# A change to a kernel

A Trainium2 kernel in raw Bass for eight cores. Each change is traced through the code before it is run; then its result is given, and at the end why.

## The inputs

From the reference program:

~~~python
D_MODEL = 1024
BATCH = 8
SEQ = 2048
DEPTH = 4
GRID_W = 64
CTX_LEN = 256
HEAD_DIM = 64
MIX_HALF = D_MODEL // 2
N_Q_HEADS = MIX_HALF // HEAD_DIM
KV_GROUP = 4
N_KV_HEADS = N_Q_HEADS // KV_GROUP
WINDOW = 128
ATTN_BLOCK = 128
AX_DIM = HEAD_DIM // 2
ROPE_BASE = 10000.0
POOL_WIDTH = MIX_HALF
POOL_WINDOWS = (2, 4, 8, 16)
N_POOL_GROUPS = len(POOL_WINDOWS)
POOL_GROUP = POOL_WIDTH // N_POOL_GROUPS
CONV_WIDTH = 31
MLP_HIDDEN = 4 * D_MODEL
Q_WIDTH = N_Q_HEADS * HEAD_DIM
KV_WIDTH = N_KV_HEADS * HEAD_DIM
IN_WIDTH = POOL_WIDTH + Q_WIDTH + 2 * KV_WIDTH
N_EVEN = (DEPTH + 1) // 2
N_ODD = DEPTH // 2
NORM_EPS = 1e-6
NEG_LOGIT = -1e30
kernel_name = 'hybrid_pool_swa_conformer_dit'
def setup_inputs(seed: int = 0) -> dict:
    key = jax.random.key(seed)
    ks = jax.random.split(key, 24)
    f32 = jnp.float32
    D = D_MODEL
    def nrm(k, shape, s):
        return jax.random.normal(k, shape, f32) * s
    return {
        'x': nrm(ks[0], (BATCH, SEQ, D), 1.0),
        'c': nrm(ks[1], (BATCH, D), 1.0),
        'ctx': nrm(ks[2], (BATCH, CTX_LEN, D), 1.0),
        'c_ctx': nrm(ks[3], (D,), 1.0),
        'w_mod': nrm(ks[4], (DEPTH, D, 6 * D), 0.5 * D ** -0.5),
        'b_mod': nrm(ks[5], (DEPTH, 6 * D), 0.02),
        'norm1_g': 1.0 + nrm(ks[6], (DEPTH, D), 0.02),
        'norm2_g': 1.0 + nrm(ks[7], (DEPTH, D), 0.02),
        'mix_w_in': nrm(ks[8], (N_EVEN, D, IN_WIDTH), D ** -0.5),
        'pool_w': nrm(ks[9], (N_EVEN, N_POOL_GROUPS, POOL_GROUP, POOL_GROUP), POOL_GROUP ** -0.5),
        'pool_scale': 1.0 + nrm(ks[10], (N_EVEN, POOL_WIDTH), 0.02),
        'attn_sink': nrm(ks[11], (N_EVEN, N_Q_HEADS), 0.5),
        'mix_w_out': nrm(ks[12], (N_EVEN, POOL_WIDTH + Q_WIDTH, D), (POOL_WIDTH + Q_WIDTH) ** -0.5),
        'conv_w_pw1': nrm(ks[13], (N_ODD, D, 2 * D), D ** -0.5),
        'conv_w_dw': nrm(ks[14], (N_ODD, CONV_WIDTH, D), CONV_WIDTH ** -0.5),
        'conv_b_dw': nrm(ks[15], (N_ODD, D), 0.02),
        'conv_ln_g': 1.0 + nrm(ks[16], (N_ODD, D), 0.02),
        'conv_ln_b': nrm(ks[17], (N_ODD, D), 0.02),
        'conv_w_pw2': nrm(ks[18], (N_ODD, D, D), D ** -0.5),
        'mlp_w1': nrm(ks[19], (DEPTH, D, MLP_HIDDEN), D ** -0.5),
        'mlp_w2': nrm(ks[20], (DEPTH, MLP_HIDDEN, D), MLP_HIDDEN ** -0.5),
        'final_g': 1.0 + nrm(ks[21], (D,), 0.02),
    }
~~~

## The kernel

This version passes the check below. Parts that the changes do not touch are left out, as marked.

~~~python
import numpy as np
from contextlib import ExitStack
import concourse.bass as bass
import concourse.mybir as mybir
from concourse.bass_utils import run_bass_kernel_spmd
F32 = mybir.dt.float32
BF16 = mybir.dt.bfloat16
ALU = mybir.AluOpType
AF = mybir.ActivationFunctionType
D = 1024
S = 2048
L = 256
NT = S + L
DEPTH = 4
EVB = -300
# ... lines 16 to 19 left out
CONVW = 31
HALF = 15
GL = 32
GC = GL + S + 64
GW = GC + L + 32
# ... lines 25 to 32 left out
class Sched:
# ... lines 34 to 38 left out
            self.E[n] = Eng(n, stack.enter_context(nc.semaphore("s_" + n)))
# ... lines 40 to 47 left out
    def _deps(self, eng, reads, writes):
        deps = {}
        def add(e, c):
# ... lines 51 to 80 left out
            eng.q.append(("wait", e.sem, c))
# ... lines 82 to 192 left out
        self.parts = parts
        self.size = size
        self.view = view
        self.slot = None
# ... lines 197 to 202 left out
    def k(self, i=0):
        return (self, i)
    def keys(self):
        return [(self, i) for i in range(self.parts)]
# ... lines 207 to 282 left out
class Rec:
# ... lines 284 to 291 left out
    def add(self, eng, emit, reads, writes, cost, dma=None, table=None, bias=0, soft=(), hold=(), pieces=1):
# ... lines 293 to 298 left out
        o.cost = cost
        o.dma = dma
        o.pieces = pieces
# ... lines 302 to 321 left out
        for s_ in soft:
# ... lines 323 to 388 left out
    def schedule(self):
# ... lines 390 to 474 left out
        while done < len(ops) or ev:
# ... lines 476 to 531 left out
            for o in batch:
                if o is None:
                    continue
                if type(o) is list:
                    for vb in o[0].bufs:
                        vb.left -= 1
                        if vb.left == 0:
                            for j in range(vb.size):
                                vb.pool.free[vb.slot + j] = True
# ... lines 541 to 546 left out
                if type(o) is tuple and len(o) == 3:
                    dqs[0 if o[0].eng == "sp" else 1].append(o)
# ... lines 549 to 558 left out
                for s_ in o.succ:
                    s_.npred -= 1
                    lat = LATPE if (o.eng != "pe" and s_.eng == "pe") else 0.0
                    s_.ready = max(s_.ready, now + lat)
                    if s_.npred == 0:
                        seq += 1
                        if s_.ready <= now + 1e-9:
                            for vb in s_.bufs:
                                vb.hot = True
                            heap_push(ready[s_.eng], (s_.prio, s_.i))
# ... lines 569 to 576 stand in the diff
    return GL + t0 if t0 < S else GC + t0 - S
def build(info=None):
    due = None
    best = None
    for _ in range(PASSES):
        got = {}
        _build(got, due, True)
        if best is None or got["total"] < best[0]:
            best = (got["total"], due)
        due = got["due"]
    return _build(info, best[1], False)
def _build(info, due, dry):
    nc = bass.Bass("TRN2", target_bir_lowering=False, dynamic_dma_scratch_size=4096)
    dt_in = {}
    def din(name, shape):
        dt_in[name] = nc.dram_tensor(name, list(shape), F32, kind="ExternalInput").ap()
        return dt_in[name]
    xp = din("xp", [128, 8 * NT])
    vecd = din("vecp", [128, sum(n for _, n in VEC_LAYOUT)])
    w_mod = din("w_mod", [DEPTH * 12, 128, 4096])
    w_kv = din("w_kv", [2, 128, 2048])
    w_q = din("w_q", [2, 128, 4096])
    w_u = din("w_u", [2, 128, 4096])
# ... lines 600 to 614 stand in the diff
        X = [SB("X%d" % t, [128, 8, TN[t]], F32) for t in range(5)]
        H = [SB("H%d" % t, [128, 8, TN[t]], BF16) for t in range(5)]
        WR = [SB("wr%d" % i, [128, 4096], BF16) for i in range(NSLOT)]
        nvec = sum(n for _, n in VEC_LAYOUT)
        VEC = SB("VEC", [128, nvec], F32)
        MODV2 = [SB("MODV%d" % i, [128, 96], F32) for i in range(2)]
        AB2 = [SB("AB%d" % i, [128, 64], F32) for i in range(2)]
        SC = SB("SC", [128, 16], BF16)
# ... lines 623 to 633 stand in the diff
        CMEAN = CONSTB[:, 544:672]
        CSQ = CONSTB[:, 672:800]
        voff = {}
        o_ = 0
        for nm, n in VEC_LAYOUT:
            voff[nm] = o_
            o_ += n
        def vec(nm, a, b):
            return VEC[:, voff[nm] + a: voff[nm] + b]
# ... lines 643 to 649 left out
        class Layout:
            def __init__(self, top=False):
                self.lo = 0
                self.hi = ARENA_W - GLOBAL_W
                self.top = top
                self.mine = []
            def pool(self, name, count, words, reserve=1, strict=False):
                slots = []
                for _ in range(count):
                    if self.top:
                        self.hi -= words
                        slots.append((self.hi, self.hi + words))
                    else:
                        slots.append((self.lo, self.lo + words))
                        self.lo += words
                assert self.lo <= self.hi, ("arena", name, self.lo, self.hi)
                p = Pool(name, slots, min(reserve, count - 1), strict)
                for i, (a, b) in enumerate(slots):
                    for (q, j, c, d) in arena_live:
                        if c < b and a < d and q not in self.mine:
                            p.blockers[i].append((q, j))
                for i, (a, b) in enumerate(slots):
                    arena_live.append((p, i, a, b))
                self.mine.append(p)
                R.pools.append(p)
                return p
        GLOBAL_W = 0
        NF, NB = 6, 3
# ... lines 678 to 680 left out
        f_p = gl.pool("f", NF, 512, 1)
# ... lines 682 to 687 left out
        def buf(pool, name, view, parts=1):
            return VBuf(pool, name, parts, 1, view)
# ... lines 690 to 741 left out
        def c_dve(n, kind="tt"):
            if kind == "stt":
                return (n + 124) / 960.0
            if kind == "2x":
                return (n / 2 + 66) / 960.0
            return (n + 66) / 960.0
        def ACT(func, f, reads, writes, n, ptr=0, soft=(), bias=0):
            tab = {"Exp": "exp", "Ln": "exp", "Sigmoid": "sig", "Silu": "silu", "Tanh": "silu"}.get(func)
            fn = {"Exp": AF.Exp, "Ln": AF.Ln, "Silu": AF.Silu, "Tanh": AF.Tanh, "Copy": AF.Copy, "Sigmoid": AF.Sigmoid,
                  "Identity": AF.Identity, "Square": AF.Square, "Relu": AF.Relu}[func]
            def emit(Sd):
                out, in_, kw = f()
                Sd.op("act", "activation", (out, in_, fn), kw, phys(reads), phys(writes))
            return R.add("act", emit, reads, writes, c_act(n, ptr), table=tab, soft=soft, bias=bias)
        def DVE(meth, f, reads, writes, cost, eng="dve", bias=0, hold=()):
            def emit(Sd):
                Sd.op(eng, meth, f(), None, phys(reads), phys(writes))
            return R.add(eng, emit, reads, writes, cost, bias=bias, hold=hold)
        def PE(f, reads, writes, cost, bias=0, hold=(), dst=()):
            def emit(Sd):
                lst = f()
                n_ = len(lst)
                for i_, (out, lhsT, rhs, st_, sp_, rd, wr) in enumerate(lst):
                    Sd.mm(out, lhsT, rhs, st_, sp_, phys(rd), phys(wr), i_ == n_ - 1)
            return R.add("pe", emit, reads, writes, cost, bias=bias, hold=hold, soft=R.after(dst))
        def DMA(q, chan, f, reads, writes, nbytes, cost=None, soft=(), bias=0, pieces=1):
            def emit(Sd):
                ch = chan() if callable(chan) else chan
                Sd.dmas(q, Sd.chan(ch), f(), phys(reads), phys(writes))
            return R.add(q, emit, reads, writes, cost if cost is not None else (0.55 if q == "pool" else 0.4), dma=nbytes, soft=soft, bias=bias, pieces=pieces)
        MMC = 0.2157
        def slab(src, cols=4096):
            vb = VBuf(wpool, "w", 1, 1, "w")
            step = cols // WSPLIT
            DMA("pool", lambda: "w%d" % vb.slot, lambda: [(vb.ap[:, i * step:(i + 1) * step], src[:, i * step:(i + 1) * step]) for i in range(WSPLIT)],
                [], vb.keys(), 128 * cols * 4, cost=0.52 * WSPLIT, pieces=WSPLIT)
            return vb
        def hk(t):
            return [k for c in range(8) for k in hc_(t, c)]
        def hc_(t, c):
            return [("H", t, c)] if c < 4 else [("H", t, c, b) for b in range(TN[t] // 128)]
        def hq(t, nl):
            return [("H", t, c, nl) for c in range(4, 8)]
# ... lines 785 to 791 stand in the diff
        ACT("Silu", lambda: (SC[:, :], vec("cvec", 0, 16), {}), VK, [("sc",)], 16)
        def load_x(t, after=()):
            DMA("sp", "x%d" % t, lambda: [(X[t][:, :, :], xp[:, 8 * T0[t]:8 * (T0[t] + TN[t])].rearrange("p (c n) -> p c n", c=8))],
                list(after), [("X", t, c) for c in range(8)], 128 * 8 * TN[t] * 4)
        def mod_slab(l, j, bias=0):
            lb = l % 2
            w = slab(w_mod[l * 12 + j])
            pb = ps("pmod")
            def f():
                lst = []
                wv = w.ap.rearrange("p (k n) -> p k n", k=8)
                for jj in range(4):
                    for k in range(8):
                        lst.append((pb.ap[:, jj * 2:jj * 2 + 2], wv[:, k, jj * 128:(jj + 1) * 128], SC[:, k * 2:k * 2 + 2], k == 0, k == 7,
                                    w.keys() + [("sc",)], pb.keys()))
                return lst
            PE(f, w.keys() + [("sc",)], pb.keys(), 32 * 0.025)
            mv = MODV2[lb][:, :].rearrange("p (j s) -> p j s", s=2)
            bm = vec("bmod", l * 48, (l + 1) * 48)
            DVE("tensor_tensor", lambda: (mv[:, 4 * j:4 * j + 4, :], pb.ap[:, 0:8].rearrange("p (j s) -> p j s", s=2),
                                          bm[:, 4 * j:4 * j + 4].unsqueeze(2).broadcast_to([128, 4, 2]), ALU.add),
                pb.keys() + VK, [("modv", lb, j)], 0.2)
            nrm = {3: 0, 9: 1}.get(j)
            if nrm is not None:
                g = vec("n1g" if nrm == 0 else "n2g", l * 8, (l + 1) * 8)
# ... lines 817 to 821 left out
                sh = mv[:, (3 * nrm) * 8:(3 * nrm + 1) * 8, :]
                for s_ in range(2):
                    DVE("scalar_tensor_tensor", lambda s_=s_: (ab[:, nrm, 0, :, s_], scv[:, :, s_], 1.0, g, ALU.add, ALU.mult),
# ... lines 825 to 829 left out
        def gate(l, which, c, s_):
            q = ((3 * which + 2) * 8 + c) * 2 + s_
            return MODV2[l % 2][:, q:q + 1]
# ... lines 833 to 836 left out
        def rstd_chain(pa, n, comb, func_out):
            pass
        def norm(t, l, nrm):
            n = TN[t]
            s_ = 1 if t == 4 else 0
            for c2 in range(4):
                ACT("Square", lambda c2=c2: (H[t][:, 2 * c2:2 * c2 + 2, :], X[t][:, 2 * c2:2 * c2 + 2, :], {}),
                    [("X", t, 2 * c2), ("X", t, 2 * c2 + 1)], hc_(t, 2 * c2) + hc_(t, 2 * c2 + 1), 2 * n)
            pa = ps("pst", parts=4, zone=1)
            def f():
                return [(pa.ap[32 * (c % 4):32 * (c % 4) + 32, 0:n], ONES[:, :], H[t][:, c, :], c < 4, c >= 4,
                         hc_(t, c) + [("ones",)], [pa.k(c % 4)]) for c in range(8)]
            PE(f, hk(t) + [("ones",)], pa.keys(), 0.55 * n / 512)
            hi = buf(b_p, "hi", "bf")
            s2 = buf(b_p, "s2", "bf")
            ACT("Copy", lambda: (hi.ap[:, 0:n], pa.ap[:, 0:n], {}), pa.keys(), hi.keys(), n, bias=EVB)
            DVE("scalar_tensor_tensor", lambda: (s2.ap[:, 0:n], hi.ap[:, 0:n], vec("negm", 0, 1), pa.ap[:, 0:n], ALU.mult, ALU.add),
                hi.keys() + pa.keys() + VK, s2.keys(), c_dve(n, "stt"), bias=EVB)
            pb = ps("prs")
            PE(lambda: [(pb.ap[:, 0:n], COMB, s2.ap[:, 0:n], True, True, s2.keys() + CK, pb.keys())], s2.keys() + CK, pb.keys(), MMC * n / 512)
            rst = buf(f_p, "rst", "f")
            ACT("Ln", lambda: (rst.ap[:, 0:n], pb.ap[:, 0:n], {"bias": EPST[:, 0:1], "scale": 1.0}), pb.keys() + [("eps",)], rst.keys(), n, 1)
            ACT("Exp", lambda: (rst.ap[:, 0:n], rst.ap[:, 0:n], {"scale": -0.5}), rst.keys(), rst.keys(), n)
            for c in range(8):
                tm = buf(f_p, "tmp", "f")
                if l is None:
                    DVE("scalar_tensor_tensor", lambda c=c, tm=tm: (tm.ap[:, 0:n], X[t][:, c, :], vec("fing", c, c + 1), rst.ap[:, 0:n], ALU.mult, ALU.mult),
                        [("X", t, c)] + rst.keys() + VK, tm.keys(), c_dve(n, "stt"))
                    DMA("sp", lambda tm=tm: "o%d" % tm.slot, lambda c=c, tm=tm: [(outp[:, 8 * T0[t] + c * n:8 * T0[t] + (c + 1) * n], tm.ap[:, 0:n])],
                        tm.keys(), [("out", t, c)], 128 * n * 4)
                else:
                    DVE("scalar_tensor_tensor", lambda c=c, tm=tm: (tm.ap[:, 0:n], X[t][:, c, :], abv(l, nrm, 0, c, s_), rst.ap[:, 0:n], ALU.mult, ALU.mult),
# ... lines 869 to 875 stand in the diff
                pb = ps("po")
                sl = slabs_[oc // 4]
                def f(oc=oc, pb=pb, sl=sl):
                    wv = sl.ap.rearrange("p (k n) -> p k n", k=8)
# ... lines 880 to 886 stand in the diff
            hid_p = lay.pool("hid", 3, 1024)
            last_l = l == DEPTH - 1
            for e_ in range(8):
                wa = slab(w1[l * 8 + e_])
                wb = slab(w2[l * 8 + e_])
                hids = {}
                def stage1(t):
                    n = TN[t]
                    hb = buf(hid_p, "hid", "bf", parts=4)
                    hids[t] = hb
                    for hc in range(4):
                        pb = ps("ph")
                        def f(hc=hc, pb=pb, wa=wa):
                            wv = wa.ap.rearrange("p (k n) -> p k n", k=8)
                            return [(pb.ap[:, 0:n], wv[:, k, hc * 128:(hc + 1) * 128], H[t][:, k, :], k == 0, k == 7,
                                     wa.keys() + hc_(t, k), pb.keys()) for k in range(8)]
                        r = buf(f_p, "rb", "f")
                        PE(f, wa.keys() + hk(t), pb.keys(), 8 * MMC * n / 512, hold=[hb, r])
                        ACT("Relu", lambda pb=pb, r=r: (r.ap[:, 0:n], pb.ap[:, 0:n], {}), pb.keys(), r.keys(), n, bias=EVB)
                        DVE("tensor_tensor", lambda hc=hc, r=r: (hb.ap[:, hc * 512:hc * 512 + n], r.ap[:, 0:n], r.ap[:, 0:n], ALU.mult),
                            r.keys(), [hb.k(hc)], c_dve(n), bias=EVB)
                def stage2(t):
                    n = TN[t]
                    s_ = 1 if t == 4 else 0
                    hb = hids[t]
                    for oc in range(8):
                        pb = ps("pm")
                        def f(oc=oc, pb=pb, wb=wb):
                            wv = wb.ap.rearrange("p (k n) -> p k n", k=4)
                            return [(pb.ap[:, 0:n], wv[:, kk, oc * 128:(oc + 1) * 128], hb.ap[:, kk * 512:kk * 512 + n], kk == 0, kk == 3,
                                     wb.keys() + [hb.k(kk)], pb.keys()) for kk in range(4)]
                        PE(f, wb.keys() + hb.keys(), pb.keys(), 4 * MMC * n / 512)
                        DVE("scalar_tensor_tensor", lambda oc=oc, pb=pb: (X[t][:, oc, :], pb.ap[:, 0:n], gate(l, 1, oc, s_), X[t][:, oc, :], ALU.mult, ALU.add),
# ... lines 920 to 936 left out
        def even_mixer(l, upd, pre=None):
            i2 = l // 2
            lay = Layout()
# ... lines 940 to 980 left out
            def proj(t, full):
# ... lines 982 to 997 left out
                for b in range(nb):
                    pv = ps("pv")
# ... lines 1000 to 1005 left out
                    def fu(b=b, pu=pu, pv=pv):
                        wv = kv.ap[:, 0:2048].rearrange("p (k n) -> p k n", k=8)
                        wuv = wu.ap.rearrange("p (k n) -> p k n", k=8)
                        lst = []
# ... lines 1010 to 1015 left out
                    rd = hk(t) + kv.keys() + (wu.keys() if full else [])
# ... lines 1017 to 1089 left out
            def poolmix(t):
# ... lines 1091 to 1094 left out
                for g4 in range(4):
                    pdd = ps("pdd")
                    def f(g4=g4, pdd=pdd):
                        lst = []
# ... lines 1099 to 1133 left out
            if first:
# ... lines 1135 to 1137 left out
                load_x(3, [("X", 1, 0)])
# ... lines 1139 to 1141 left out
            wo = [slab(w_out[i2 * 2]), slab(w_out[i2 * 2 + 1])]
# ... lines 1143 to 1158 left out
            poolmix(3)
            if upd:
                out(4)
            out(0)
            att(2)
            out(1)
            att(3)
            out(2)
            out(3)
# ... lines 1168 to 1188 stand in the diff
                n = TN[t]
                for c in range(8):
                    cc = c % 2
                    sl = P1[c // 2]
                    pa = ps("pa")
                    pg = ps("pg")
                    sg = buf(f_p, "sig", "f")
                    g = buf(c_p, "gst", "bf")
                    for (colo, pb) in ((256 + cc * 128, pg), (cc * 128, pa)):
                        def f(colo=colo, pb=pb, sl=sl):
                            wv = sl.ap.rearrange("p (k n) -> p k n", k=8)
                            return [(pb.ap[:, 0:n], wv[:, k, colo:colo + 128], H[t][:, k, :], k == 0, k == 7,
# ... lines 1201 to 1210 stand in the diff
                if t == 4:
# ... lines 1212 to 1252 stand in the diff
                DVE("scalar_tensor_tensor", lambda: (s2.ap[:, 0:n], hi.ap[:, 0:n], vec("negm", 0, 1), pst.ap[:, 0:n], ALU.mult, ALU.add),
                    hi.keys() + pst.keys() + VK, s2.keys(), c_dve(n, "stt"), bias=EVB)
                pm = ps("pmean")
                pq = ps("psq")
                PE(lambda: [(pm.ap[:, 0:n], CMEAN, s2.ap[:, 0:n], True, True, s2.keys() + CK, pm.keys()),
                            (pq.ap[:, 0:n], CSQ, s2.ap[:, 0:n], True, True, s2.keys() + CK, pq.keys())],
                   s2.keys() + CK, pm.keys() + pq.keys(), 2 * MMC * n / 512)
                m = buf(f_p, "mean", "f")
                v = buf(f_p, "var", "f")
                ACT("Copy", lambda: (m.ap[:, 0:n], pm.ap[:, 0:n], {}), pm.keys(), m.keys(), n, bias=EVB)
                DVE("tensor_tensor", lambda: (v.ap[:, 0:n], m.ap[:, 0:n], m.ap[:, 0:n], ALU.mult), m.keys(), v.keys(), c_dve(n), bias=EVB)
                DVE("scalar_tensor_tensor", lambda: (v.ap[:, 0:n], v.ap[:, 0:n], -1.0, pq.ap[:, 0:n], ALU.mult, ALU.add), v.keys() + pq.keys(), v.keys(), c_dve(n, "stt"), bias=EVB)
                DVE("tensor_scalar_max", lambda: (v.ap[:, 0:n], v.ap[:, 0:n], 0.0), v.keys(), v.keys(), c_dve(n, "2x"), bias=EVB)
                ACT("Ln", lambda: (v.ap[:, 0:n], v.ap[:, 0:n], {"bias": EPST[:, 0:1], "scale": 1.0}), v.keys() + [("eps",)], v.keys(), n, 1)
# ... lines 1267 to 1276 stand in the diff
                yfs = []
                for c in range(8):
# ... lines 1279 to 1285 stand in the diff
                glu(4)
            glu(0)
            for c in range(8):
                build_dg(c)
            if has4:
                dwln(4)
            glu(1)
            dwln(0)
# ... lines 1294 to 1296 left out
            W2 = [slab(pw2[i2 * 2]), slab(pw2[i2 * 2 + 1])]
# ... lines 1298 to 1305 left out
        ORD = [4, 0, 1, 2, 3]
        load_x(4)
        mod_slab(0, 0)
        mod_slab(0, 1)
        load_x(0, [("modv", 0, 1)])
        mod_slab(0, 2)
        mod_slab(0, 3)
        norm(4, 0, 0)
        norm(0, 0, 0)
# ... lines 1315 to 1322 stand in the diff
        for l in range(DEPTH):
            upd = l < 2
            tiles = ORD if upd else ORD[1:]
            if l % 2 == 0:
                even_mixer(l, upd, pre0 if l == 0 else None)
            else:
                conv_mixer(l, tiles)
            if l == 0:
                gpad()
            mlp(l, tiles, None)
# ... lines 1333 to 1345 left out
        for o in order:
            for (vb, s_) in o.allocs:
                vb.slot = s_
                bind(Sd, vb)
            o.emit(Sd)
        for nm, ch in Sd.chans.items():
            if nm[0] == "o":
                Sd.E["sp"].q.append(("wait", ch.sem, ch.count))
        with nc.Block() as block:
            Sd.flush(block)
    return nc
def _chunkT(v):
# ... lines 1358 to 1364 stand in the diff
    for g, w in enumerate((2, 4, 8, 16)):
        lo = np.clip(t - w // 2, 0, Sx)
        hi = np.clip(t + w - w // 2, 0, Sx)
        cntv = (hi - lo).astype(np.float32)
        M = np.zeros((Sx, Sx), np.float32)
        for to in range(Sx):
            M[lo[to]:hi[to], to] = np.float32(1.0) / cntv[to]
            M[to, to] -= 1.0
# ... lines 1373 to 1378 left out
    bands = np.ascontiguousarray(bands.reshape(20, 128, 128).transpose(1, 0, 2).reshape(128, 20 * 128))
    j = np.arange(128)[:, None]
    q = np.arange(128)[None, :]
    m0 = (j >= q).astype(np.float32)
    m1 = (j <= q).astype(np.float32)
    masks = np.concatenate([m0, m1], axis=1)
    inv = (10000.0 ** (-np.arange(0, 32, 2, dtype=np.float32) / np.float32(32))).astype(np.float32)
    tt = np.arange(S)
    row = (tt // 64).astype(np.float32)
    col = (tt % 64).astype(np.float32)
    rc = np.ones((128, NT), np.float32)
    rs = np.zeros((128, NT), np.float32)
    for p in range(128):
# ... lines 1392 to 1395 left out
        rc[p, :S] = np.cos(ang.astype(np.float32))
        sn = np.sin(ang.astype(np.float32))
        rs[p, :S] = -sn if r < 16 else sn
    pidx = np.arange(128)
    dd = pidx % 64
    pp = (pidx // 64) * 64 + (dd // 32) * 32 + np.where(dd % 32 < 16, dd % 32 + 16, dd % 32 - 16)
    perm = np.zeros((128, 128), np.float32)
    perm[pp, pidx] = 1.0
    rs = np.ascontiguousarray(rs[pp, :])
# ... lines 1405 to 1413 stand in the diff
    w = np.asarray(w, np.float32)
    return w.reshape(nk, 128, ncol).transpose(1, 0, 2).reshape(128, nk * ncol)
def _prep_shared(inp):
    f = lambda a: np.ascontiguousarray(np.asarray(a, np.float32))
    sh = {}
    wm = f(inp["w_mod"])
    sh["w_mod"] = np.stack([_rows(wm[l][:, j * 512:(j + 1) * 512], 8, 512) for l in range(DEPTH) for j in range(12)])
    sh["bmod"] = np.concatenate([_chunkT(inp["b_mod"][l]) for l in range(DEPTH)], axis=1)
    sh["n1g"] = np.concatenate([_chunkT(inp["norm1_g"][l]) for l in range(DEPTH)], axis=1)
    sh["n2g"] = np.concatenate([_chunkT(inp["norm2_g"][l]) for l in range(DEPTH)], axis=1)
    d = np.arange(64)
    kcols = np.concatenate([1024 + g * 64 + d for g in range(2)])
    vcols = np.arange(1152, 1280)
    qcols = np.concatenate([np.concatenate([512 + (g * 4 + c) * 64 + d for g in range(2)]) for c in range(4)])
    wi = f(inp["mix_w_in"])
    kvc = np.concatenate([kcols, vcols])
    sh["w_kv"] = np.stack([_rows(wi[i][:, kvc], 8, 256) for i in range(2)])
    sh["w_q"] = np.stack([_rows(wi[i][:, qcols], 8, 512) for i in range(2)])
    sh["w_u"] = np.stack([_rows(wi[i][:, 0:512], 8, 512) for i in range(2)])
    pw = f(inp["pool_w"])
    sh["pool_w"] = np.stack([pw[i].transpose(1, 0, 2).reshape(128, 512) for i in range(2)])
    sh["pscale"] = np.concatenate([_chunkT(inp["pool_scale"][i]) for i in range(2)], axis=1)
    p = np.arange(128)
    sh["sinkc"] = np.concatenate([np.stack([np.asarray(inp["attn_sink"], np.float32)[i][(p // 64) * 4 + c] for c in range(4)], axis=1)
                                  for i in range(2)], axis=1).astype(np.float32)
    arows = np.concatenate([np.concatenate([512 + (g * 4 + c) * 64 + d for g in range(2)]) for c in range(4)])
    rows = np.concatenate([np.arange(512), arows])
    wo = f(inp["mix_w_out"])[:, rows, :]
# ... lines 1442 to 1456 stand in the diff
    m2 = f(inp["mlp_w2"])
    sh["w1"] = np.stack([_rows(m1[l][:, e * 512:(e + 1) * 512], 8, 512) for l in range(DEPTH) for e in range(8)])
    sh["w2"] = np.stack([_rows(m2[l][e * 512:(e + 1) * 512, :], 4, 1024) for l in range(DEPTH) for e in range(8)])
    sh["fing"] = _chunkT(inp["final_g"])
    constb, bands, rope, negm = _consts()
    sh["bands"] = bands
    sh["constb"] = constb
    sh["ropet"] = rope
    sh["negm"] = negm
    return {k: np.ascontiguousarray(v, dtype=np.float32) for k, v in sh.items()}
def _pack_vec(sh, cv):
    m = {k: v for k, v in sh.items() if k not in [nm for nm, _ in VEC_LAYOUT]}
    m["vecp"] = np.ascontiguousarray(np.concatenate([cv if nm == "cvec" else sh[nm] for nm, _ in VEC_LAYOUT], axis=1), dtype=np.float32)
    return m
def run(inputs, cores=8):
    x = np.asarray(inputs["x"], np.float32)
    ctx = np.asarray(inputs["ctx"], np.float32)
    c = np.asarray(inputs["c"], np.float32)
    c_ctx = np.asarray(inputs["c_ctx"], np.float32)
    sh = _prep_shared(inputs)
    in_maps = []
    for b in range(cores):
        cv = np.stack([_chunkT(c[b]), _chunkT(c_ctx)], axis=2).reshape(128, 16)
        m = _pack_vec(sh, cv)
        xt = np.concatenate([x[b].T, ctx[b].T], axis=1)
        m["xp"] = np.ascontiguousarray(np.concatenate([_rows(xt[:, T0[t]:T0[t] + TN[t]], 8, TN[t]) for t in range(5)], axis=1))
# ... lines 1483 to 1486 left out
    for r in res.results:
        o = np.asarray(r["outp"]).reshape(128, 4, 8, 512)
        outs.append(np.ascontiguousarray(o.transpose(1, 3, 2, 0).reshape(S, D)))
    return np.stack(outs, axis=0).astype(np.float32)
def kernel(**inputs):
    return run(inputs)
~~~

## The check

Each version is built for the chip and then run in the instruction-level simulator with its race detector on. The run must end, and the outputs must be finite and agree with the reference within bounds. A version can fail by a data race, a semaphore race, a deadlock, NaN or inf, wrong values, a read of memory that it has not written, or a refusal by the build. The simulator fills memory that was never written with NaN and refuses most reads of bytes that still belong to an earlier tile.

## Change 1, to the kernel above

~~~diff
--- before.py
+++ after.py
@@ -569,8 +569,8 @@
                         else:
                             heap_push(ev, (s_.ready, seq, (s_,)))
         return order, now, busy
-VEC_LAYOUT = [("n1g", 32), ("n2g", 32), ("bmod", 192), ("pscale", 8), ("sinkc", 8), ("bdw", 16),
-              ("lng", 16), ("lnb", 16), ("fing", 8), ("cvec", 16), ("negm", 1)]
+VEC_LAYOUT = [("n1g", 32), ("n2g", 32), ("bmod", 192), ("pscale", 8), ("sinkc", 8), ("bdw", 32),
+              ("lng", 32), ("lnb", 32), ("fing", 8), ("cvec", 16), ("negm", 1)]
 TN = [512, 512, 512, 512, 256]
 T0 = [0, 512, 1024, 1536, 2048]
 def gcol(t0):
@@ -600,15 +600,16 @@
     pool_w = din("pool_w", [2, 128, 512])
     w_out = din("w_out", [4, 128, 4096])
     pw1 = din("pw1", [8, 128, 4096])
-    dwT = din("dwT", [128, 512])
+    dwT = din("dwT", [128, 1024])
     pw2 = din("pw2", [4, 128, 4096])
     w1 = din("w1", [DEPTH * 8, 128, 4096])
     w2 = din("w2", [DEPTH * 8, 128, 4096])
-    constd = din("constb", [128, 800])
+    constd = din("constb", [128, 864])
     bandd = din("bands", [128, 2560])
     ropet = din("ropet", [128, 2 * S])
     outp = nc.dram_tensor("outp", [128, 8 * S], F32, kind="ExternalOutput").ap()
-    gscr = nc.dram_tensor("gscr", [D, GW], BF16).ap()
+    gscr = nc.dram_tensor("gscr", [8, 2, 128, GW // 2], BF16).ap()
+    tscr = nc.dram_tensor("tscr", [5, 8, 65536], BF16).ap()
     with ExitStack() as st:
         def SB(name, shape, dt):
             return st.enter_context(nc.sbuf_tensor(name, shape, dt))
@@ -623,11 +624,12 @@
         ONES = SB("ONES", [128, 32], BF16)
         ONE1 = SB("ONE1", [128, 64], BF16)
         EPST = SB("EPST", [128, 1], F32)
-        CONSTB = SB("CONSTB", [128, 800], BF16)
-        ARENA_W = 17200
+        CONSTB = SB("CONSTB", [128, 864], BF16)
+        ARENA_W = 17120
         ART = SB("ARENA", [128, ARENA_W], F32)
         PSB = st.enter_context(nc.psum_tensor("ps", [128, 4096], F32))
-        IDB = CONSTB[:, 0:32]
+        IDB = CONSTB[:, 0:16]
+        EVOD = [CONSTB[:, 800:832], CONSTB[:, 832:864]]
         MSK = CONSTB[:, 32:288].rearrange("p (a b) -> p a b", a=2)
         PRM = CONSTB[:, 288:416]
         COMB = CONSTB[:, 416:544]
@@ -785,7 +787,7 @@
         VK = [("vec",)]
         CK = [("const",)]
         DMA("sp", "const", lambda: [(VEC[:, :], vecd)], [], VK, 128 * nvec * 4)
-        DMA("pool", "constb", lambda: [(CONSTB[:, :], constd)], [], CK, 128 * 800 * 4)
+        DMA("pool", "constb", lambda: [(CONSTB[:, :], constd)], [], CK, 128 * 864 * 4)
         DVE("memset", lambda: (ONES[:, :], 1.0 / 1024.0), [], [("ones",)], 0.1)
         DVE("memset", lambda: (ONE1[:, :], 1.0), [], [("one1",)], 0.1)
         DVE("memset", lambda: (EPST[:, :], EPS), [], [("eps",)], 0.1)
@@ -869,7 +871,7 @@
                         [("X", t, c)] + rst.keys() + abkeys(l, nrm, s_), tm.keys(), c_dve(n, "stt"))
                     ACT("Identity", lambda c=c, tm=tm: (H[t][:, c, :], tm.ap[:, 0:n], {"bias": abv(l, nrm, 1, c, s_), "scale": 1.0}),
                         tm.keys() + abkeys(l, nrm, s_), hc_(t, c), n, 1)
-        def proj_out(slabs_, t, l):
+        def proj_out(slabs_, t, l, split=False):
             n = TN[t]
             s_ = 1 if t == 4 else 0
             for oc in range(8):
@@ -880,7 +882,13 @@
                     return [(pb.ap[:, 0:n], wv[:, k, (oc % 4) * 128:(oc % 4 + 1) * 128], H[t][:, k, :], k == 0, k == 7,
                              sl.keys() + hc_(t, k), pb.keys()) for k in range(8)]
                 PE(f, sl.keys() + hk(t), pb.keys(), 8 * MMC * n / 512)
-                DVE("scalar_tensor_tensor", lambda oc=oc, pb=pb: (X[t][:, oc, :], pb.ap[:, 0:n], gate(l, 0, oc, s_), X[t][:, oc, :], ALU.mult, ALU.add),
+                def fx(oc=oc, pb=pb):
+                    xv, pv = X[t][:, oc, :], pb.ap[:, 0:n]
+                    if split:
+                        xv = xv.rearrange("q (n p) -> q p n", p=2)
+                        pv = pv.rearrange("q (p n) -> q p n", p=2)
+                    return (xv, pv, gate(l, 0, oc, s_), xv, ALU.mult, ALU.add)
+                DVE("scalar_tensor_tensor", fx,
                     pb.keys() + gkeys(l, 0) + [("X", t, oc)], [("X", t, oc)], c_dve(n, "stt"), bias=EVB)
         def mlp(l, tiles, hook):
             lay = Layout(top=True)
@@ -1168,21 +1176,20 @@
         def conv_mixer(l, tiles):
             i2 = l // 2
             lay = Layout()
-            GRW = 540
+            GRW = 268
             NG = 3
             y_p = lay.pool("y", 8, 512, 7, True)
-            dwt_p = lay.pool("dwt", 1, 256)
-            c_p = lay.pool("c", 6, 256, 5, True)
-            grep_p = lay.pool("grep", NG, 2 * GRW)
+            c_p = lay.pool("c", 7, 256, 6, True)
+            grep_p = lay.pool("grep", NG, 4 * GRW)
             dgw_p = lay.pool("dgw", 8, 512)
-            dwt = buf(dwt_p, "dwt", "f")
-            DMA("sp", "dwt", lambda: [(dwt.ap[:, 0:256], dwT[:, i2 * 256:(i2 + 1) * 256])], [], dwt.keys(), 128 * 256 * 4)
+            dwt = buf(f_p, "dwt", "f")
+            DMA("sp", "dwt", lambda: [(dwt.ap[:, 0:512], dwT[:, i2 * 512:(i2 + 1) * 512])], [], dwt.keys(), 128 * 512 * 4)
             dg = [buf(dgw_p, "dgw", "bf") for _ in range(8)]
             def build_dg(c):
                 def f():
                     d4 = dwt.ap.rearrange("p (c x) -> p c x", c=8)
-                    return (dg[c].ap.rearrange("p (x m) -> p x m", m=32), IDB.unsqueeze(1).broadcast_to([128, 32, 32]),
-                            d4[:, c, :].unsqueeze(2).broadcast_to([128, 32, 32]), ALU.mult)
+                    return (dg[c].ap.rearrange("p (x m h) -> p x m h", m=16, h=2), IDB.unsqueeze(1).unsqueeze(3).broadcast_to([128, 32, 16, 2]),
+                            d4[:, c, :].rearrange("p (x h) -> p x h", h=2).unsqueeze(2).broadcast_to([128, 32, 16, 2]), ALU.mult)
                 DVE("tensor_tensor", f, CK + dwt.keys(), dg[c].keys(), 1.15)
             P1 = [slab(pw1[i2 * 4 + i]) for i in range(4)]
             def glu(t):
@@ -1201,10 +1208,14 @@
                                      sl.keys() + hc_(t, k), pb.keys()) for k in range(8)]
                         PE(f, sl.keys() + hk(t), pb.keys(), 8 * MMC * n / 512, hold=[sg, g])
                     ACT("Tanh", lambda sg=sg, pg=pg: (sg.ap[:, 0:n], pg.ap[:, 0:n], {"scale": 0.5}), pg.keys(), sg.keys(), n, bias=EVB)
-                    DVE("scalar_tensor_tensor", lambda sg=sg, pa=pa, g=g: (g.ap[:, 0:n], sg.ap[:, 0:n], 1.0, pa.ap[:, 0:n], ALU.add, ALU.mult),
+                    DVE("scalar_tensor_tensor", lambda sg=sg, pa=pa, g=g: (g.ap[:, 0:n].rearrange("q (p n) -> q n p", p=2), sg.ap[:, 0:n].rearrange("q (n p) -> q n p", p=2), 1.0,
+                                                                              pa.ap[:, 0:n].rearrange("q (n p) -> q n p", p=2), ALU.add, ALU.mult),
                         pa.keys() + sg.keys(), g.keys(), c_dve(n, "stt"), bias=EVB)
-                    DMA("sp", lambda g=g: "g%d" % g.slot, lambda c=c, g=g: [(gscr[c * 128:(c + 1) * 128, gcol(T0[t]):gcol(T0[t]) + n], g.ap[:, 0:n])],
+                    DMA("sp", lambda g=g: "g%d" % g.slot, lambda c=c, g=g: [(bass.AP(tensor=gscr.tensor, offset=c * 256 * (GW // 2) + gcol(T0[t]) // 2 - 1,
+                                                                                    ap=[[GW // 2, 128], [128 * (GW // 2) + 1, 2], [1, n // 2]]),
+                                                                            g.ap[:, 0:n].rearrange("q (p n) -> q p n", p=2))],
                         g.keys(), [("Gd", c, t)], 128 * n * 2)
+            before = {tiles[i + 1]: tiles[i] for i in range(len(tiles) - 1)}
             def chunk(t, c, pst, ys, yfs):
                 n = TN[t]
                 gr = buf(grep_p, "grep", "bf")
@@ -1212,41 +1223,43 @@
                     rd = [("Gd", c, 4)]
                 else:
                     rd = [("Gd", c, tj) for tj in range(max(0, t - 1), min(3, t + 1) + 1)]
-                w = n + 28
-                q0 = gcol(T0[t]) - HALF
+                nh = n // 2
+                w = nh + 12
                 def fl():
-                    gv = gr.ap.rearrange("p (j x) -> p j x", j=4)
-                    return [(gv[32 * s4:32 * s4 + 32, :, 0:w],
-                             gscr[c * 128:(c + 1) * 128, q0 + s4:q0 + s4 + w].rearrange("(j m) t -> m j t", j=4)) for s4 in range(4)]
-                DMA("sp", lambda: "gr%d" % gr.slot, fl, rd + [("gpad",)], gr.keys(), 128 * 4 * w * 2, cost=1.85, pieces=4)
+                    gv = gr.ap.rearrange("p (j x) -> p j x", j=8)
+                    e0 = (gcol(T0[t]) - HALF - 1) // 2
+                    return [(gv[32 * a:32 * a + 32, :, 0:w],
+                             gscr[c, :, :, e0 + a:e0 + a + w].rearrange("h (m j) t -> (h m) j t", j=8)) for a in range(4)]
+                DMA("sp", lambda: "gr%d" % gr.slot, fl, rd + [("gpad",)], gr.keys(), 128 * 8 * w * 2, cost=1.85, pieces=4)
                 py = ps("py", parts=1)
                 def f():
-                    gv = gr.ap.rearrange("p (j x) -> p j x", j=4)
-                    d4 = dg[c].ap.rearrange("p (j r m) -> p j r m", j=4, m=32)
+                    gv = gr.ap.rearrange("p (j x) -> p j x", j=8)
+                    d4 = dg[c].ap.rearrange("p (j r m) -> p j r m", j=8, m=32)
                     lst = []
-                    for r in range(8):
-                        for j in range(4):
-                            lst.append((py.ap[32 * j:32 * j + 32, 0:n], d4[:, j, r, :], gv[:, j, 4 * r:4 * r + n], r == 0, r == 7,
-                                        dg[c].keys() + gr.keys(), py.keys()))
+                    for x in range(2):
+                        for r in range(4):
+                            for j in range(4):
+                                lst.append((py.ap[32 * j:32 * j + 32, x * nh:(x + 1) * nh], d4[:, 4 * x + j, r, :], gv[:, 4 * x + j, 4 * r:4 * r + nh], r == 0, r == 3,
+                                            dg[c].keys() + gr.keys(), py.keys()))
                     return lst
-                y = buf(y_p, "y", "f")
-                PE(f, dg[c].keys() + gr.keys(), py.keys(), 8 * 0.216 * n / 512)
+                y = buf(y_p, "y", "f", parts=2)
+                PE(f, dg[c].keys() + gr.keys(), py.keys(), max(0.87 * n / 512, 0.8))
                 yf = buf(c_p, "ybf", "bf")
                 yq = buf(c_p, "ysq", "bf")
-                bd = vec("bdw", i2 * 8 + c, i2 * 8 + c + 1)
-                ACT("Identity", lambda: (y.ap[:, 0:n], py.ap[:, 0:n], {"bias": bd, "scale": 1.0}), py.keys() + VK, y.keys(), n, 1, bias=EVB)
+                for x in range(2):
+                    bd = vec("bdw", (i2 * 8 + c) * 2 + x, (i2 * 8 + c) * 2 + x + 1)
+                    ACT("Identity", lambda x=x, bd=bd: (y.ap[:, x * nh:(x + 1) * nh], py.ap[:, x * nh:(x + 1) * nh], {"bias": bd, "scale": 1.0}), py.keys() + VK, [y.k(x)], nh, 1, bias=EVB)
                 ACT("Square", lambda: (yq.ap[:, 0:n], y.ap[:, 0:n], {}), y.keys(), yq.keys(), n)
                 DVE("tensor_copy", lambda: (yf.ap[:, 0:n], y.ap[:, 0:n]), y.keys(), yf.keys(), c_dve(n, "2x"))
                 ys.append(y)
                 yfs.append((yf, yq))
-                if c % 2 == 1:
-                    (f0, q0_), (f1, q1_) = yfs[c - 1], yfs[c]
-                    def fst():
-                        return [(pst.ap[32 * i:32 * i + 32, 0:n], ONES[:, :], b_.ap[:, 0:n], c == 1, c == 7,
-                                 [("ones",)] + b_.keys(), [pst.k(i)]) for i, b_ in enumerate((f0, q0_, f1, q1_))]
-                    PE(fst, [("ones",)] + f0.keys() + q0_.keys() + f1.keys() + q1_.keys(), pst.keys(), 0.23 * n / 512)
+                def fst():
+                    return [(pst.ap[32 * i:32 * i + 32, 0:nh], EVOD[i % 2], b_.ap[:, x * nh:(x + 1) * nh], c == 0 and x == 0, c == 7 and x == 1,
+                             CK + b_.keys(), [pst.k(i)]) for x in range(2) for i, b_ in enumerate((yf, yf, yq, yq))]
+                PE(fst, CK + yf.keys() + yq.keys(), pst.keys(), 0.23 * n / 512)
             def ln(t, pst, ys):
-                n = TN[t]
+                nt = TN[t]
+                n = nt // 2
                 hi = buf(b_p, "hi", "bf")
                 s2 = buf(b_p, "s2", "bf")
                 ACT("Copy", lambda: (hi.ap[:, 0:n], pst.ap[:, 0:n], {}), pst.keys(), hi.keys(), n, bias=EVB)
@@ -1267,10 +1280,21 @@
                 ACT("Exp", lambda: (v.ap[:, 0:n], v.ap[:, 0:n], {"scale": -0.5}), v.keys(), v.keys(), n)
                 for c in range(8):
                     y = ys[c]
-                    DVE("tensor_tensor", lambda y=y: (y.ap[:, 0:n], y.ap[:, 0:n], m.ap[:, 0:n], ALU.subtract), y.keys() + m.keys(), y.keys(), c_dve(n))
-                    DVE("tensor_tensor", lambda y=y: (y.ap[:, 0:n], y.ap[:, 0:n], v.ap[:, 0:n], ALU.mult), y.keys() + v.keys(), y.keys(), c_dve(n))
-                    ACT("Silu", lambda y=y, c=c: (H[t][:, c, :], y.ap[:, 0:n], {"bias": vec("lnb", i2 * 8 + c, i2 * 8 + c + 1), "scale": vec("lng", i2 * 8 + c, i2 * 8 + c + 1)}),
-                        y.keys() + VK, hc_(t, c), n, 2)
+                    def bc(z):
+                        return z.ap[:, 0:n].unsqueeze(1).broadcast_to([128, 2, n])
+                    def yv(y):
+                        return y.ap[:, 0:nt].rearrange("q (x n) -> q x n", x=2)
+                    DVE("tensor_tensor", lambda y=y: (yv(y), yv(y), bc(m), ALU.subtract), y.keys() + m.keys(), y.keys(), c_dve(nt))
+                    DVE("tensor_tensor", lambda y=y: (yv(y), yv(y), bc(v), ALU.mult), y.keys() + v.keys(), y.keys(), c_dve(nt))
+                    for x in range(2):
+                        q = (i2 * 8 + c) * 2 + x
+                        ACT("Silu", lambda y=y, x=x, q=q, c=c: (H[t][:, c, x * n:(x + 1) * n], y.ap[:, x * n:(x + 1) * n], {"bias": vec("lnb", q, q + 1), "scale": vec("lng", q, q + 1)}),
+                            [y.k(x)] + VK, hc_(t, c), n, 1)
+                    tp = before.get(t)
+                    DMA("sp", "t%d" % c, lambda c=c: [(tscr[t, c, 0:128 * nt].rearrange("(x q n) -> q x n", x=2, q=128), H[t][:, c, :].rearrange("q (x n) -> q x n", x=2))],
+                        hc_(t, c) + ([("Td", tp, c)] if tp is not None else []), [("Td", t, c)], 128 * nt * 2)
+                    DMA("sp", "h%d" % c, lambda c=c: [(H[t][:, c, :], tscr[t, c, 0:128 * nt].rearrange("(q n) -> q n", q=128))],
+                        [("Td", t, c)] + (hc_(tp, c) if tp is not None else []), hc_(t, c), 128 * nt * 2)
             def dwln(t):
                 pst = ps("pstat", parts=4, zone=1)
                 ys = []
@@ -1279,7 +1303,7 @@
                     chunk(t, c, pst, ys, yfs)
                 ln(t, pst, ys)
             def out(t):
-                proj_out(W2, t, l)
+                proj_out(W2, t, l, True)
                 norm(t, l, 1)
             has4 = 4 in tiles
             if has4:
@@ -1315,8 +1339,9 @@
         def gpad():
             zb = buf(f_p, "zero", "bf")
             DVE("memset", lambda: (zb.ap[:, 0:512], 0.0), [], zb.keys(), 0.5)
-            DMA("sp", "gpad", lambda: [(gscr[:, a:b].rearrange("(c p) t -> p c t", p=128), zb.ap[:, 0:512].rearrange("p (c t) -> p c t", c=8)[:, :, 0:b - a])
-                                       for (a, b) in ((0, GL), (GL + S, GC), (GC + L, GW))], zb.keys() + [("X", 3, 7)], [("gpad",)], 3000000, cost=15.0)
+            DMA("sp", "gpad", lambda: [(gscr[:, h, :, a:b].rearrange("c p t -> p c t"), zb.ap[:, 0:512].rearrange("p (c t) -> p c t", c=8)[:, :, 0:b - a])
+                                       for h in range(2)
+                                       for (a, b) in ((0, GL // 2 - 1 + h), ((GL + S) // 2 - 1 + h, GC // 2 - 1 + h), ((GC + L) // 2 - 1 + h, GW // 2))], zb.keys() + [("X", 3, 7)], [("gpad",)], 3000000, cost=15.0)
         def pre0():
             mod_slab(0, 4)
             mod_slab(0, 5)
@@ -1358,7 +1383,8 @@
     v = np.asarray(v, np.float32).reshape(-1, 128)
     return np.ascontiguousarray(v.T)
 def _consts():
-    ident = np.tile(np.eye(32, dtype=np.float32), (4, 1)) * np.float32(0.5)
+    ident = np.concatenate([np.tile(np.eye(16, dtype=np.float32), (8, 1)) * np.float32(0.5), np.zeros((128, 16), np.float32)], axis=1)
+    par = np.arange(128)[None, :] % 2
     bands = np.zeros((4, 5, 128, 128), np.float32)
     Sx = 384
     t = np.arange(Sx)
@@ -1405,9 +1431,10 @@
     rope = np.concatenate([np.concatenate([rc[:, T0[t_]:T0[t_] + TN[t_]], rs[:, T0[t_]:T0[t_] + TN[t_]]], axis=1) for t_ in range(4)], axis=1)
     quad = (np.arange(128) // 32)
     comb = np.full((128, 128), 1.0 / 16, np.float32)
-    cmean = np.where((quad % 2 == 0)[:, None], np.float32(1.0 / 16), np.float32(0)) * np.ones((1, 128), np.float32)
-    csq = np.where((quad % 2 == 1)[:, None], np.float32(1.0 / 16), np.float32(0)) * np.ones((1, 128), np.float32)
-    constb = np.concatenate([ident, masks, perm, comb, cmean, csq], axis=1).astype(np.float32)
+    cmean = np.where(quad[:, None] == par, np.float32(1.0 / 16), np.float32(0))
+    csq = np.where(quad[:, None] == 2 + par, np.float32(1.0 / 16), np.float32(0))
+    evod = np.concatenate([np.where(np.arange(128)[:, None] % 2 == q_, np.float32(1.0 / 1024), np.float32(0)) * np.ones((1, 32), np.float32) for q_ in range(2)], axis=1)
+    constb = np.concatenate([ident, masks, perm, comb, cmean, csq, evod], axis=1).astype(np.float32)
     negm = np.where(np.arange(128) % 32 < 16, 0.0, -1.0).astype(np.float32)[:, None]
     return constb, bands, rope, negm
 def _rows(w, nk, ncol):
@@ -1442,15 +1469,27 @@
     sh["w_out"] = np.stack([_rows(wo[i][:, h * 512:(h + 1) * 512], 8, 512) for i in range(2) for h in range(2)])
     pcols = np.concatenate([np.concatenate([np.arange(2 * s_ * 128, 2 * s_ * 128 + 256), np.arange(1024 + 2 * s_ * 128, 1024 + 2 * s_ * 128 + 256)])
                             for s_ in range(4)])
+    pin = np.arange(128)
+    pcols = pcols.reshape(16, 128)[:, 16 * (pin % 8) + pin // 8].reshape(-1)
     p1 = f(inp["conv_w_pw1"])[:, :, pcols]
     sh["pw1"] = np.stack([_rows(p1[i][:, h * 512:(h + 1) * 512], 8, 512) for i in range(2) for h in range(4)])
     dw = np.asarray(inp["conv_w_dw"], np.float32)
-    dw4 = np.zeros((2, 32, D), np.float32)
-    dw4[:, :CONVW] = dw
-    sh["dwT"] = np.concatenate([dw4[i].reshape(8, 4, 8, 4, 32).transpose(1, 4, 2, 3, 0).reshape(128, 256) for i in range(2)], axis=1)
-    sh["bdw"] = np.concatenate([_chunkT(inp["conv_b_dw"][i]) for i in range(2)], axis=1)
-    sh["lng"] = np.concatenate([_chunkT(inp["conv_ln_g"][i]) for i in range(2)], axis=1)
-    sh["lnb"] = np.concatenate([_chunkT(inp["conv_ln_b"][i]) for i in range(2)], axis=1)
+    pt = np.arange(128)
+    sft = 2 * (pt // 32) + 1 - (pt % 32) // 16
+    dwt = np.zeros((2, 128, 8, 8, 4, 2), np.float32)
+    for q_ in range(128):
+        for r in range(4):
+            for ph in range(2):
+                tap = 8 * r + sft[q_] - ph
+                if 0 <= tap < CONVW:
+                    dwt[:, q_, :, :, r, ph] = dw[:, tap, :].reshape(2, 8, 8, 16)[:, :, :, q_ % 16]
+    sh["dwT"] = np.concatenate([dwt[i].reshape(128, 512) for i in range(2)], axis=1)
+    def _half(v):
+        v = np.asarray(v, np.float32).reshape(8, 2, 64)
+        return np.ascontiguousarray(np.repeat(v, 2, axis=2).reshape(16, 128).T)
+    sh["bdw"] = np.concatenate([_half(inp["conv_b_dw"][i]) for i in range(2)], axis=1)
+    sh["lng"] = np.concatenate([_half(inp["conv_ln_g"][i]) for i in range(2)], axis=1)
+    sh["lnb"] = np.concatenate([_half(inp["conv_ln_b"][i]) for i in range(2)], axis=1)
     p2 = f(inp["conv_w_pw2"])
     sh["pw2"] = np.stack([_rows(p2[i][:, h * 512:(h + 1) * 512], 8, 512) for i in range(2) for h in range(2)])
     m1 = f(inp["mlp_w1"])
~~~

### Trace

**1. The hunks, in order.**
- VEC_LAYOUT: bdw, lng and lnb go from 16 to 32 columns.
- dwT becomes [128,1024], constb 864 columns, gscr [8,2,128,GW//2]; tscr [5,8,65536] is new DRAM.
- CONSTB grows, the arena shrinks, IDB is 16 wide, EVOD is new.
- proj_out gets `split`, which permutes the views of X and PSUM.
- conv_mixer: pools resized, dwt moves to `f_p`, build_dg uses 4-D views, glu stores phase-split, chunk and ln are rewritten, and two DMAs per (t, c) go through tscr on channels `t%d` and `h%d`.
- gpad issues six pieces. Host constants and weights are repacked.

**2. Space.** VEC grows by 48 fp32 words, 192 bytes per partition; CONSTB by 64 bf16, 128 bytes. ARENA_W falls by 80 words, 320 bytes, so the total is unchanged. Conv pools: 8·512 + 7·256 + 3·1072 + 8·512 = 13200 words, against 13224 before, while the arena lost 80. The global f pool takes 6·512 = 3072. The width of the b pool is not printed; at 256 words for 512 bf16 the sum would be 13200+3072+768 = 17040, under 17120. The even mixer's pools are left out, so its fit cannot be formed.

**3. Does gpad plus glu cover every gscr column that chunk reads?** GC=2144, GW=2432, row 1216. The glu AP has offset `c*256*1216 + gcol//2 - 1` and phase step `128*1216+1`. For t=0, phase 0 lands at 15..270 and phase 1 at 16..271. The four long tiles fill 15..1038 and 16..1039; t=4 fills 1071..1198 and 1072..1199. gpad for h=0 writes 0..14, 1039..1070, 1199..1215; for h=1 it writes 0..15, 1040..1071, 1200..1215. No gap and no overlap. The widest piece is 32 of the 64 columns per c in zb.

**4. Chunk reads.** e0 = (gcol−16)/2: 8 at t=0, 264 at t=1, 776 at t=3, 1064 at t=4. With w = 268 the last columns are 278 (t=0) and 1046 (t=3); with w = 140, 1206 (t=4). All are inside 1216. The t=1 tile reads 264..534, touching tiles 0 and 2, both in `rd`. The grouping (h m) is uniform, since 16 steps of 8·1216 equal the h step 128·1216. The slot holds 4·268 words = 8·268 bf16, and the last rhs slice ends at 12+256 = 268.

**5. Are the taps right?** Partition q = 32a+16h+m holds channel row 8m+j, and pcols puts channel 16j+m there. Column a+x+e0 at phase h is time 2(a+x)−14−h. An output at 2u+ph with x = 4r+u needs tap 8r+2a+1−h−ph. The host's `tap = 8 * r + sft[q_] - ph` with sft = 2a+1−h is the same, and taps outside 0..30 stay zero. dg columns are (j, r, m, h), so the output partition is 32j+2m+ph and the half x holds channels 64x+16j+m. `_half` repeats each of 64 channels twice, giving index 2(16j+m)+ph, which matches.

**6. PSUM groups in py.** x=0 runs r=0..3 in each quadrant, then x=1 starts with r==0 in the same bank and quadrant. Does that second start harm x=0? The Trainium skill's PSUM page says a first matmul clears the bits of its bank and quadrants, not the data. The x=0 groups have already issued r=3, and none adds later. Both column halves are written before `Identity` reads them.

**7. Statistics.** fst starts only at c==0, x==0, once per quadrant i, and fourteen more half-steps plus the final one add into columns 0:nh. Quadrants 0 and 1 take even and odd partitions of y, quadrants 2 and 3 those of y². cmean chooses quad == par, csq 2+par, each with 32 rows at 1/16, the hi and lo halves. The mean therefore lands on the partition parity of its phase. ln reads pst[:,0:n] with n = nt//2, which is all written.

**8. The DRAM turn.** The store address is x·128n + q·n + u with q = 2(16j+m)+ph, that is channel·nt + ph·n + u. The load gives partition = channel, column = ph·n+u. proj_out views PSUM as (p n) and X as (n p), both [128,2,n], so times agree. Other callers keep split False. tscr's 65536 equals 128·512.

**9. Ordering of the turn.** The store reads hc_(t,c) after both Silu writes; the load reads `("Td", t, c)` and rewrites hc_(t,c), so it waits for the store's completion. glu's reads of H[t] precede Silu by the same keys. Could two DMAs on `t0` be in flight? The store for t reads ("Td", tp, c), a wait on its predecessor; `h%d` reads hc_(tp,c), the bytes the previous load wrote. If norm has rewritten those, ACT already follows PE, which followed the load. The first tile of layer 3 has tp None, yet its slabs need ring slots, and every layer-1 tile has used the older slabs first. NSLOT is not printed, but the mlp alone takes 16 slabs.

**10. Slots.** dwt holds one of six f slots until build_dg(7); five remain for sig, rst, tmp, mean and var. build_dg does not itself take an f slot. The c pool grows to seven, and yf/yq are now consumed per chunk rather than per pair, which loosens its demand. The allocator's internals are not printed, so a stall cannot be shown.

**11. Operands.** build_dg has three free dims per operand on 128 partitions; `s3s3d3_tt` takes three 3-D patterns. dg, X and y accesses start at partition 0. The glu operands are [128,n,2], with a bf16 SBUF output, one PSUM input. y has two part keys, and `Square` and `tensor_copy` read both. The DMAs keep one dtype on each side. The late-binding lambdas take c, x and y as defaults or from a per-call scope.

**12. Weighing.** Layout, taps, statistics and the un-permutation agree by number. The riskiest new access is the in-place turn of H through tscr, closed by the `Td` key and the `hc_(tp,c)` read on the load and the `Td` tp read on the next store. What remains is unseen: the even mixer's arena sum under 17120 words and the slot scheduler. The forecast is that the version passes.

Verdict before the run: it passes the check (chance of passing: 81 in 100).

### Result

The version passed the check. It also gave the right result on a Trainium2 chip.

## Why change 1 passed

A near version failed with a semaphore race:

~~~text
SemaphoreRace: PE (I-7732) waits for semaphore $140 c_h3 >= 112, which can be met by SP (I-25199) (incremented it to 112) and also by SP (I-25202) (incremented it to 128): on hardware the wait may pass after either.
~~~

From that version to this one:

~~~diff
--- before.py
+++ after.py
@@ -1180,5 +1180,5 @@
             NG = 3
             y_p = lay.pool("y", 8, 512, 7, True)
-            c_p = lay.pool("c", 6, 256, 5, True)
+            c_p = lay.pool("c", 7, 256, 6, True)
             grep_p = lay.pool("grep", NG, 4 * GRW)
             dgw_p = lay.pool("dgw", 8, 512)
@@ -1216,4 +1216,5 @@
                                                                             g.ap[:, 0:n].rearrange("q (p n) -> q p n", p=2))],
                         g.keys(), [("Gd", c, t)], 128 * n * 2)
+            before = {tiles[i + 1]: tiles[i] for i in range(len(tiles) - 1)}
             def chunk(t, c, pst, ys, yfs):
                 n = TN[t]
@@ -1280,5 +1281,4 @@
                 for c in range(8):
                     y = ys[c]
-                    T = buf(c_p, "T", "bf", parts=2)
                     def bc(z):
                         return z.ap[:, 0:n].unsqueeze(1).broadcast_to([128, 2, n])
@@ -1289,10 +1289,11 @@
                     for x in range(2):
                         q = (i2 * 8 + c) * 2 + x
-                        ACT("Silu", lambda y=y, x=x, q=q, T=T: (T.ap[:, x * n:(x + 1) * n], y.ap[:, x * n:(x + 1) * n], {"bias": vec("lnb", q, q + 1), "scale": vec("lng", q, q + 1)}),
-                            [y.k(x)] + VK, [T.k(x)], n, 1)
-                    DMA("sp", lambda T=T: "t%d" % T.slot, lambda T=T, c=c: [(tscr[t, c, 0:128 * nt].rearrange("(x q n) -> q x n", x=2, q=128), T.ap[:, 0:nt].rearrange("q (x n) -> q x n", x=2))],
-                        T.keys(), [("Td", t, c)], 128 * nt * 2)
-                    DMA("sp", "h%d" % (c % 4), lambda c=c: [(H[t][:, c, :], tscr[t, c, 0:128 * nt].rearrange("(q n) -> q n", q=128))],
-                        [("Td", t, c)], hc_(t, c), 128 * nt * 2)
+                        ACT("Silu", lambda y=y, x=x, q=q, c=c: (H[t][:, c, x * n:(x + 1) * n], y.ap[:, x * n:(x + 1) * n], {"bias": vec("lnb", q, q + 1), "scale": vec("lng", q, q + 1)}),
+                            [y.k(x)] + VK, hc_(t, c), n, 1)
+                    tp = before.get(t)
+                    DMA("sp", "t%d" % c, lambda c=c: [(tscr[t, c, 0:128 * nt].rearrange("(x q n) -> q x n", x=2, q=128), H[t][:, c, :].rearrange("q (x n) -> q x n", x=2))],
+                        hc_(t, c) + ([("Td", tp, c)] if tp is not None else []), [("Td", t, c)], 128 * nt * 2)
+                    DMA("sp", "h%d" % c, lambda c=c: [(H[t][:, c, :], tscr[t, c, 0:128 * nt].rearrange("(q n) -> q n", q=128))],
+                        [("Td", t, c)] + (hc_(tp, c) if tp is not None else []), hc_(t, c), 128 * nt * 2)
             def dwln(t):
                 pst = ps("pstat", parts=4, zone=1)
~~~

The place most likely to break was the counting on the channels that carry H back from `tscr`. The near version used `"h%d" % (c % 4)`, so chunks 3 and 7 of every tile shared `c_h3`, and a load depended only on `("Td", t, c)` and on writing its own `hc_(t, c)`. Nothing held one load until the previous load on that channel had landed.

The message shows the effect: PE waits for 112, the seventh increment of 16, while SP I-25202 may bring the eighth, to 128. At two loads per tile those are likely the fourth tile's c=3 and c=7; the message does not name the chunks.

The rule comes from the message, and the Trainium skill's DMA page agrees: when two DMAs in flight share a semaphore, engine completions of the later one can fill the count early.

The passing version gives each chunk `"h%d" % c` and adds `(hc_(tp, c) if tp is not None else [])` to the load's reads, with `before` naming the previous tile. Load t therefore waits for the bytes that load tp wrote, so within a layer one load at a time is open on a channel. The added `("Td", tp, c)` read does the same for the stores on `t%d`.

The trace in hindsight. The forecast was right, by the real cause. Step 9 decided it: it asked whether two DMAs on one channel could be in flight, and closed both channels with the `("Td", tp, c)` and `hc_(tp,c)` reads. One sentence is too wide: step 11 says "The DMAs keep one dtype on each side", which holds for the DMAs on "sp" but not for the widened "constb" load, which goes from the F32 `constd` to the BF16 `CONSTB` on "pool"; the version before the change loaded it the same way, so nothing turned on it. Layer 3's first tile, where `tp` is None, was argued in step 9 from an unprinted NSLOT; step 2 assumed the b pool's width and left the even mixer's arena sum open; step 10 left the allocator open. The simulator pass settles these for the build and the detector; the chip's right result shows that run only.

To carry over. When a change adds DMAs on named channels inside a tile loop, check, for each wait on a channel's count, that every load or store on that channel which the wait does not count is ordered after the wait or after the increments that the wait counts; one that is ordered after neither leaves the wait unsound.
